# A change to a kernel

A Trainium2 kernel in raw Bass. Each change is traced through the code before it is run; then its result is given, and at the end why.

## The inputs

From the reference program:

~~~python
D_MODEL = 1024
BATCH = 1
SEQ = 512
DEPTH = 1
CHUNK = 64
QBLOCK = 128
SB_HEADS = 8
SB_HEAD_DIM = 64
SB_WIDTH = SB_HEADS * SB_HEAD_DIM
HG_HEADS = 8
HG_KDIM = 64
HG_VDIM = 64
HG_WIDTH = HG_HEADS * HG_KDIM
HG_VWIDTH = HG_HEADS * HG_VDIM
N_BRANCHES = 2
N_GROUPS = 4
EXPERTS_PER_GROUP = 4
N_EXPERTS = N_GROUPS * EXPERTS_PER_GROUP
TOP_K_INNER = 2
D_EXPERT = 512
IN_COLS = 3 * SB_WIDTH + 2 * HG_WIDTH + 2 * HG_VWIDTH + N_BRANCHES * D_MODEL
EPS = 1e-6
MEM_LEN = 256
RET_HEADS = 8
RET_DK = 64
RET_DV = 64
RET_CHUNK = 128
RET_WIDTH = RET_HEADS * RET_DV
RET_THETA_BASE = 10000.0
DIFF_HEADS = 4
DIFF_DQK = 64
DIFF_DV = 2 * DIFF_DQK
DIFF_WIDTH = DIFF_HEADS * DIFF_DV
Q_BLOCK = 128
MIX_WIDTH = RET_WIDTH + DIFF_WIDTH
RET_QK_COLS = RET_HEADS * RET_DK
DIFF_QK_COLS = DIFF_HEADS * 2 * DIFF_DQK
IN_SIZES = (RET_QK_COLS, RET_QK_COLS, RET_WIDTH, RET_WIDTH, DIFF_QK_COLS, DIFF_QK_COLS, DIFF_WIDTH)
XATTN_HEADS = 4
XATTN_DH = D_MODEL // XATTN_HEADS
def setup_inputs(seed=0):
    out = dict(first_inputs(seed))
    for name, value in second_inputs(seed + 1).items():
        if name != "x":
            out[name + "_2"] = value
    return out
def setup_inputs(seed=0):
    import zlib
    import numpy as np
    out = dict(_drawn_inputs(seed))
    spreads = {}
    factors = {'hg_norm_g': 3.816,
     'b_router_group': 3.286,
     'b_router_expert': 4.951,
     'diff_q_gain_2': 5.593,
     'diff_k_gain_2': 4.491,
     'diff_subln_2': 6.119,
     'group_scale_2': 4.301,
     'norm_x_2': 8.0,
     'norm_mem_2': 8.0,
     'xq_gain_2': 8.0,
     'xk_gain_2': 8.0,
     'norm_ffn_2': 13.956}
    for name, (base, spread) in spreads.items():
        noise = np.random.default_rng([zlib.crc32(name.encode()), seed]).standard_normal(out[name].shape)
        drawn = base * np.exp(spread * noise) if base else spread * noise
        out[name] = __import__('jax').numpy.asarray(drawn.astype(out[name].dtype))
    for name, factor in factors.items():
        out[name] = (out[name] * factor).astype(out[name].dtype)
    return out
~~~

## The kernel

This version passes the check below. Parts that the changes do not touch are left out, as marked.

~~~python
from contextlib import ExitStack
import numpy as np
import concourse.bass as bass
from concourse import mybir
F32 = mybir.dt.float32
F32R = mybir.dt.float32r
I32 = mybir.dt.int32
U8 = mybir.dt.uint8
ALU = mybir.AluOpType
ACT = mybir.ActivationFunctionType
AX = mybir.AxisListType.X
P = 128
# ... lines 13 to 16 left out
NE = 16
# ... lines 18 to 32 left out
    def then_inc(self, *_):
        return self
class Counts:
# ... lines 36 to 39 left out
    def mark(self, name, *events, by=1):
        self.n[name] = self.n.get(name, 0) + by
        for e in events:
            assert e not in self.now, e
            self.now[e] = (name, self.n[name])
        return self.sem(name), by
    def at(self, event):
        if event is None or self.known is None:
            return None, 0
        name, value = self.known[event]
# ... lines 50 to 133 left out
    def buf(self, use):
        return self.aps[self.place.get(use, 0) % len(self.aps)]
# ... lines 136 to 158 left out
def staggered(items, width, every=1):
    active, items, turn = [], list(items), 0
    while items or active:
        turn += 1
        if items and len(active) < width and turn % every == 0:
# ... lines 164 to 238 left out
def build(nc, t, force_dense=False):
    ctx = ExitStack()
    with ctx:
        _build(nc, t, ctx, force_dense)
def _build(nc, t, ctx, force_dense):
# ... lines 244 to 249 left out
    at, mark, newest = counts.at, counts.mark, counts.newest
# ... lines 251 to 324 left out
    def plan_slot(w, k0, nk, n0, n, part):
# ... lines 326 to 328 left out
        s.src = w[k0 * P:(k0 + nk) * P, n0:n0 + n].rearrange("(k p) n -> p k n", p=P)
# ... lines 330 to 448 left out
    td3 = tdram.rearrange("(i p) d -> p i d", p=P)
    rt = rest(156, 12)
    rt_at = [0]
    def rtile(*shape):
        n = int(np.prod(shape))
        a = rt[:, rt_at[0]:rt_at[0] + n]
        rt_at[0] += n
        assert rt_at[0] <= 12 * KB
        if len(shape) == 2:
            return a.rearrange("p (a b) -> p a b", b=shape[1])
        if len(shape) == 3:
            return a.rearrange("p (a b c) -> p a b c", b=shape[1], c=shape[2])
        return a
    lg, gm, ge, gs_ = rtile(NT, 20), rtile(NT), rtile(NT, 4), rtile(NT)
    prod, ein, m1, m2 = rtile(NT, 4, 4), rtile(NT, 4), rtile(NT), rtile(NT)
    fg, sel1, sel2 = rtile(NT, 4), rtile(NT, 4), rtile(NT, 4)
    fgw, sel1w, sel2w = rtile(NT), rtile(NT), rtile(NT)
    k1, k2, both, c1 = rtile(NT, 4, 4), rtile(NT, 4, 4), rtile(NT, 16), rtile(NT, 16)
    pb, cm, fl, pp, pf = rtile(NT, 16), rtile(1), rtile(1), rtile(NT, 16), rtile(NT, 2)
    w1, w2 = stat(NT), stat(NT)
    comb = stat(64).rearrange("p (i e) -> p i e", i=NT)
    mem3 = rest(168, 8).rearrange("p (i d) -> p i d", i=2)
    kn = mem3
    mT = [on_k(x[:, :]) for x in (YH, YL)]
    kTm = on_k(rest(120, 8))
    v_m = rest(128, 8).rearrange("p (i d) -> p i d", i=2)
    mscr = ring(split(rest(136, 8), 2) + scratch2,
                [("sq", "nm", 0), ("sq", "nm", 1), ("cp", "nm", 0), ("q", "nm", 0, 0), ("q", "nm", 0, 1),
                 ("cp", "nm", 1), ("q", "nm", 1, 0), ("q", "nm", 1, 1)] + [("hn", f"xk{n}", i) for n in range(2) for i in range(2)])
    NM = ("nm", 2, 2, [mem3[:, i, :] for i in range(2)], mscr, mscr, sc("nmem"), mT, stat(2), stat(2))
    xss = stat(16)
    XG = ring(split(rest(176, 8), 2), [("xg", e) for e in range(NE)])
    XT = [[on_k(XTF[:, (2 * q + n) * 4 * KB:(2 * q + n + 1) * 4 * KB]) for q in range(2)] for n in range(2)]
    AT = [[ATF[:, (2 * q + n) * 2 * KB:(2 * q + n + 1) * 2 * KB] for q in range(2)] for n in range(2)]
    SG = split(rest(184, 4), 2)
    OB = split(R1[:, 0:8 * KB], 2)
    od = odram.rearrange("(s e) d -> s e d", e=NE)
    YB = [rest(136 + 4 * i, 4) for i in range(8)]
    AD = [by4(x) for x in split(rest(136, 16), 2)]
    SGD = by4(rest(152, 8))
    xr = x1
    h2 = hT
    fgb, lamb, lp = rest(168, 4), rest(172, 1), rest(173, 1)[:, 0:128]
    gains = stat(KT)
    scratch3 = ring(split(rest(176, 16), 4), [("q", "n2", *x) for x in rows2])
    spare = split(rest(152, 16), 4)
    row, ss1, r1, ss2_, r2 = (stat(NT) for _ in range(5))
    lsum, dgain = stat(4), stat(4)
    nlam = lsum[:, 3:4]
    mixT = on_k(R1[:, :])
    dqT, dkT, dv, rqT, rkT, rv, rg = (four(k) for k in (104, 112, 136, 144, 152, 160, 168))
    w_small = rest(176, 16)
    wk_mem = split(w_small[:, 0:8 * KB], 4)
    wk = ring(wk_mem, [("hn", x, i) for x in ("dq", "dk") for i in range(NT)])
    wp = ring(split(w_small[:, 8 * KB:16 * KB], 4), [("wp", x, i) for x in ("dq", "dk", "rq", "rk") for i in range(NT)]
              + [(x, p) for p in range(4) for x in ("kz", "rST", "rsq")])
    wkr = ring(wk_mem, [("rw", p, hh) for p in range(4) for hh in range(2)])
    dss, dst_, rss = stat(64), stat(32), stat(32)
    cos, sin = by4(cc("cos")), by4(cc("sin"))
    rot = rest(192, 2)
    g_chunk = const_arrays()[2]
    up = cc("upto").unsqueeze(1).to_broadcast([P, 4, P])
    scratch4 = ring(split(rest(176, 16), 4), [("q", "n3", *x) for x in rows2] + [("sq", "n3", i) for i in range(NT)])
    ssx, rowx, qss = stat(NT), stat(NT), stat(16)
    qTx = on_k(rest(136, 16))
    wxs = ring(split(rest(160, 8), 4), [("wx", n, i) for n in range(2) for i in range(NT)])
    wxq = ring(split(rest(168, 8), 4), [("hn", f"xq{n}", i) for n in range(2) for i in range(NT)])
    wxw = ring(split(rest(104, 16), 8))
    xst = [stat(4) for _ in range(4)]
    oT = [by4(x[:, :]) for x in (OH, OL)]
    PT = [rest(152, 4), rest(156, 4)]
    scratch5 = ring(split(R1[:, 0:8 * KB], 2), norm_order("n4", NT, 2))
    tmp5 = ring(split(R1[:, 8 * KB:16 * KB], 4), [("q", "n4", *x) for x in rows2])
    N4 = ("n4", NT, 2, [xr[:, i, :] for i in range(NT)], scratch5, tmp5, sc("nffn"), h2, stat(NT), stat(NT))
    aT = [x[:, :].rearrange("p (f n) -> p f n", f=FT) for x in (AFH, AFL)]
    sgp = ring(split(R1[:, 0:16 * KB], 8), [("sg", f) for f in range(FT)])
    od3 = t["out"][0].rearrange("(i p) d -> p i d", p=P)
    def halves(src, k0):
        return [x[:, k0:k0 + 4, :] for x in src]
    class Steps:
        def __init__(self):
            self.n = 0
    def tensor(pe):
        def turn(tag, i, src, event, frees=None):
            for half in range(2):
                b, old = banks.use("main", (tag, i, half))
                pe.wait_ge(*at(event))
                pe.wait_ge(*at(old))
                for k in range(4):
                    x = pe.transpose(cols(b, k), cols(src, 4 * half + k), ident)
                ev = [(tag, "t", i, half)]
                if half and frees:
                    ev.append(("free", frees))
                x.then_inc(*mark("pe_turned", *ev))
        def turn4(b, src):
            for c in range(4):
                x = pe.transpose(cols(b, c), cols(src, c), ident)
            return x
        def seg(name, src, ready, way=""):
            c0, nk, nj, feat = SEG[name]
            bs = [banks.use("main", (way + name, j)) for j in range(nj)]
            for k in range(nk):
                c = c0 + k
                hi, lo = chunk(CHH, c), chunk(CHL, c)
                for j in range(nj):
                    b, old = bs[j]
                    if k == 0:
                        pe.wait_ge(*at(old))
                    pe.wait_ge(*at(ready(k, j)))
                    pe.wait_ge(*at((way, "lo", c)))
                    js = slice(j * P, (j + 1) * P)
                    if feat:
                        l, r = (hi[:, js], lo[:, js]), [x[:, k, :] for x in src]
                    else:
                        l, r = [x[:, k, js] for x in src], (hi, lo)
                    pe.matmul(b[:, 0:r[0].shape[1]], l[0], r[0], k == 0, False)
                    pe.matmul(b[:, 0:r[0].shape[1]], l[1], r[0], False, False)
                    m = pe.matmul(b[:, 0:r[0].shape[1]], l[0], r[1], False, k == nk - 1)
                    ev = []
                    if k == nk - 1:
                        ev.append(("full", way + name, j))
                    if j == nj - 1:
                        ev.append((way, "done", c))
                    if ev:
                        m.then_inc(*mark(way + "pe_dense", *ev))
                    yield
        def rows_of(tag):
            return lambda k, j: (tag, "lo", j, 1)
        def all_of(tag, nt=NT):
            return lambda k, j: (tag, "lo", nt - 1, 1)
        pe.wait_ge(*at("ident"))
        for i in range(NT):
            turn("n1", i, scratch1.buf(("cp", "n1", i)), ("n1", "c", i), ("cp", "n1", i))
        drain(seg("q_sb", hT, all_of("n1")))
        drain(seg("k_sb", hT, all_of("n1")))
        drain(seg("v_sb", hT, rows_of("n1")))
        def sb_item(h, i):
            pr, po, nk, dg = h // 2, 64 * (h % 2), (i + 1) * P, slice(i * P, (i + 1) * P)
            z, old = banks.use("zp", ("z", h, i))
            pe.wait_ge(*at(("q_sb", pr)))
            pe.wait_ge(*at(("k_sb", pr)))
            pe.wait_ge(*at(old))
            pe.matmul(z[:, 0:nk], q_sb[po:po + 64, pr, dg], k_sb[po:po + 64, pr, 0:nk], True, True).then_inc(
                *mark("pe_sb", ("sbz", h, i)))
            yield from pause(3 + SB[0] + SB[1])
            b, old = banks.use("tp", ("sbt", h, i))
            pe.wait_ge(*at(("sba", h, i)))
            pe.wait_ge(*at(old))
            a = sbA.buf(("sbA", h, i))
            for j in range(i + 1):
                x = pe.transpose(cols(b, j), cols(a, j), ident)
            x.then_inc(*mark("pe_sb", ("sbt", h, i), ("free", ("sbA", h, i))))
            yield from pause(1 + SB[2])
            d = sbD.buf(("sbD", h, i))
            pe.wait_ge(*at(("sbd", h, i)))
            pe.wait_ge(*at(("v_sb", i)))
            if h > 1:
                pe.wait_ge(*at(("y_sb", h - 2)))
            for j in range(i + 1):
                m = pe.matmul(psum[7][po:po + 64, dg], v_sb[:, j, h * 64:(h + 1) * 64], cols(d, j), j == 0, j == i)
            m.then_inc(*mark("pe_sb", ("sbo", h, i), ("free", ("sbD", h, i))))
        sb_gen = staggered([sb_item(h, i) for h, i in sb_items], SB[3], SB[4])
        w3 = chain(seg("q_hg", hT, all_of("n1")), seg("f_hg", hT, all_of("n1")), seg("v_hg", hT, rows_of("n1")),
                   seg("g_hg", hT, rows_of("n1")), seg("gs0", hT, all_of("n1")))
        interleave(pe.stepping(w3), sb_gen)
        drain(sb_gen)
        ends = Steps()
        def hg_begin(p):
            yield
        def hg_level(p, n):
            yield from pause(HG_LEVEL[0] + 1 + HG_LEVEL[1] if n < 7 else 3)
            if n < 7:
                l = r = KQ.buf(("K", p, n))
            else:
                l, r = k_hg[:, p, :], q_hg[:, p, :]
            for hh in range(2):
                b, old = banks.use("zp", ("hgs", p, n, hh))
# ... lines 626 to 630 left out
                ev = [("hgs", p, n, hh)]
                if hh and n < 7:
                    ev.append(("free", ("K", p, n)))
                m.then_inc(*mark("pe_hg", *ev))
            yield from pause(HG_LEVEL[2] + 1)
        def hg_end(p):
# ... lines 637 to 642 left out
            turn4(b, work.buf(("Kd", p))).then_inc(*mark("pe_hg", ("hgt", p), ("free", ("Kd", p))))
# ... lines 644 to 650 left out
                m = pe.matmul(cols(b, c), cols(kt, c), v_hg[:, c, p * P:(p + 1) * P], True, True)
            m.then_inc(*mark("pe_hg", ("hgu", p), ("free", ("Kt", p))))
            yield from pause(1 + HG_END[2])
            b, old = banks.use("op", ("hgo", p))
            q, s, sp = work.buf(("Q", p)), work.buf(("ST", p)), SCP.buf(("S", p))
            pe.wait_ge(*at(("hgc", p, 7, 1)))
            pe.wait_ge(*at(("hgv", p)))
            pe.wait_ge(*at(("v_hg", 3)))
            pe.wait_ge(*at(old))
            if p == 0:
                pe.wait_ge(*at(("y_sb", 7)))
            for c in range(4):
                if c:
                    pe.matmul(cols(b, c), cols(q, c), cols(s, c - 1), True, False)
                for hh in range(2):
                    m = pe.matmul(b[:, c * P + 64 * hh:c * P + 64 * hh + 64], sp[:, hh * 512 + c * P:hh * 512 + (c + 1) * P],
                                  v_hg[:, c, p * P + 64 * hh:p * P + 64 * hh + 64], c == 0, c == 0 or hh == 1)
            m.then_inc(*mark("pe_hg", ("hgo", p), ("free", ("S", p)), ("free", ("Q", p)), ("free", ("ST", p))))
            yield from pause(3)
            b, old = banks.use("tp", ("hgy", p))
            pe.wait_ge(*at(("hgn", p)))
            pe.wait_ge(*at(old))
            turn4(b, work.buf(("sq", p))).then_inc(*mark("pe_hg", ("hgy", p), ("free", ("sq", p))))
            yield
        hg_gen = staggered(hg_items(hg_begin, hg_level, hg_end), 4, HG_EVERY)
        interleave(seg("gs1", hT, all_of("n1")), hg_gen)
        interleave(chain(seg("gh0", hT, all_of("n1")), seg("gh1", hT, all_of("n1"))), hg_gen)
        def hg_split():
            yield from pause(4)
        def gates_on():
            while ends.n < 4:
                yield
        w3 = chain(gates_on(), *(seg(f"bs{n}", y_sb, lambda k, j: ("y_sb", 2 * k + 1)) for n in range(2)))
        hg_gen = chain(hg_gen, hg_split())
        interleave(pe.stepping(w3), hg_gen)
        pe.flush()
        drain(hg_gen)
        drain(pe.stepping(chain(*(seg(f"bh{n}", y2, lambda k, j: ("y2", k)) for n in range(2)))))
        for n in range(2):
            drain(pe.stepping(seg(f"wo{n}", mgT, lambda k, j: ("mg", k))))
        for i in range(NT):
            turn("tT", i, tn[:, i, :], ("tn", i))
        b, old = banks.use("main", "logits")
        pe.wait_ge(*at(old))
        for name in ("wr", "wr2"):
            pe.wait_ge(*at(name))
        for i in range(NT):
            pe.wait_ge(*at(("tT", "c", i, 1)))
            for k in range(KT):
                m = pe.matmul(b[:, i * 20:(i + 1) * 20], tT[:, k, i * P:(i + 1) * P], wr[:, k, :], k == 0, k == KT - 1)
        m.then_inc(*mark("pe_route", "logits"))
        b, old = banks.use("main", "ranks")
        pe.wait_ge(*at("both"))
        pe.wait_ge(*at(old))
        for i in range(NT):
            for j in range(i + 1):
                pe.matmul(b[:, i * 16:(i + 1) * 16], ones if j < i else cc("before"), both[:, j, :], j == 0, j == i)
        for j in range(NT):
            m = pe.matmul(b[:, 64:80], ones, both[:, j, :], j == 0, j == NT - 1)
        m.then_inc(*mark("pe_route", "ranks"))
        for i in range(2):
            turn("nm", i, mscr.buf(("cp", "nm", i)), ("nm", "c", i), ("cp", "nm", i))
        def k_turn(n, i):
            b, old = banks.use("tp", ("kt", n, i))
            pe.wait_ge(*at((f"xk{n}", "n", i)))
            pe.wait_ge(*at(old))
            turn4(b, kn[:, i, n * 512:(n + 1) * 512]).then_inc(*mark("pe_turned", ("kt", n, i)))
        def seg_turned(name, src, ready, then):
            at_end = SEG[name][1] - 1
            n, nj = 0, SEG[name][2]
            for _ in seg(name, src, ready):
                if n // nj == at_end:
                    pe.postpone(PD[0] + PD[1] + PD[2], lambda j=n % nj: then(j))
                n += 1
                yield
        for n in range(2):
            drain(pe.stepping(seg_turned(f"xk{n}", mT, rows_of("nm"), lambda i, n=n: k_turn(n, i))))
        pe.flush()
        def v_mem(way):
            for n in range(2):
                drain(seg(f"xv{n}", mT, rows_of("nm"), way))
        def sparse():
            def turn_x(e):
                turn("x", e, XG.buf(("xg", e)), ("xg", e), ("xg", e))
            def times(b, pairs, w0, event, *more):
                n = len(pairs)
                for k in range(0, n, 2):
                    w = w0 + k // 2
                    pe.wait_ge(*at(("wlo", w)))
                    hi, lo = wide(0, w), wide(1, w)
                    for q in range(2):
                        l = pairs[k + q]
                        pe.matmul(b, l[0], hi[:, q, :], k + q == 0, False)
                        pe.matmul(b, l[1], hi[:, q, :], False, False)
                        m = pe.matmul(b, l[0], lo[:, q, :], False, k + q == n - 1)
                    ev = [("wdone", w)] + ([event, *more] if k + 2 == n else [])
                    m.then_inc(*mark("pe_expert", *ev))
            turn_x(0)
            w = 0
            for e in range(NE + 1):
                if e < NE:
                    bg, old_g = banks.use("main", ("bg", e))
                    bu, old_u = banks.use("main", ("bu", e))
                    pairs = [[q[:, k, :] for q in XT[e % 2]] for k in range(KT)]
                    pe.wait_ge(*at(("xlo", e, 1)))
                    pe.wait_ge(*at(old_g))
                    times(bg, pairs, w, ("mg", "e", e))
                    pe.wait_ge(*at(old_u))
                    times(bu, pairs, w + 4, ("mu", "e", e))
                    w += 8
                    if e + 1 < NE:
                        turn_x(e + 1)
                if e > 0:
                    s = SG[(e - 1) % 2]
                    b, old = banks.use("tp", ("ta", e - 1))
                    pe.wait_ge(*at(("gu", e - 1)))
                    pe.wait_ge(*at(old))
                    turn4(b, s).then_inc(*mark("pe_turned", ("ta", e - 1)))
                    pairs = [[cols(q, k) for q in AT[(e - 1) % 2]] for k in range(4)]
                    for n in range(2):
                        b, old = banks.use("zp", ("down", e - 1, n))
                        pe.wait_ge(*at(("alo", e - 1)))
                        pe.wait_ge(*at(old))
                        times(b, pairs, w, ("md", e - 1, n))
                        w += 2
            v_mem("sp_")
            pe.wait_ge(*at(("full", "sp_xv1", 1)))
            pe.nop().then_inc(sem("join_pe"), 1)
        def dense():
            s0 = 0
            for e in range(NE + 1):
                if e < NE:
                    for which in range(2):
                        w = moe_slots[s0:s0 + 2]
                        s0 += 2
                        for f in range(4):
                            b, old = banks.use("main", ("dg", e, which, f))
                            pe.wait_ge(*at(old))
                            pe.wait_ge(*at(("tT", "c", NT - 1, 1)))
                            for k in range(KT):
                                pe.wait_ge(sem(f"w_land{w[k // 4].i}"), w[k // 4].landed)
                                m = pe.matmul(b, w[k // 4].ap[:, k % 4, f * P:(f + 1) * P], tT[:, k, :], k == 0, k == KT - 1)
                            m.then_inc(*mark("de_pe", ("dg", e, which, f)))
                if e > 0:
                    a = AD[(e - 1) % 2]
                    for n in range(2):
                        w = moe_slots[s0]
                        s0 += 1
                        pe.wait_ge(sem(f"w_land{w.i}"), w.landed)
                        pe.wait_ge(*at(("da", e - 1, 3)))
                        for i in range(NT):
                            b, old = banks.use("zp", ("dd", e - 1, n, i))
                            pe.wait_ge(*at(old))
                            for f in range(4):
                                m = pe.matmul(b, a[:, f, i * P:(i + 1) * P], w.ap[:, f, :], f == 0, f == 3)
                            m.then_inc(*mark("de_pe", ("dd", e - 1, n, i)))
            v_mem("de_")
            pe.wait_ge(*at(("full", "de_xv1", 1)))
            pe.nop().then_inc(sem("join_pe"), 1)
        state = banks.state()
        def again():
            banks.back_to(state)
        fork(pe, dense, sparse, again)
        banks.holder.clear()
        for i in range(NT):
            turn("n2", i, xr[:, i, :], None)
        def d_turn(x, i):
            b, old = banks.use("tp", ("tp", x, i))
            pe.wait_ge(*at((x, "n", i)))
            pe.wait_ge(*at(old))
            turn4(b, wp.buf(("wp", x, i))).then_inc(*mark("pe_turned", ("tp", x, i), ("free", ("wp", x, i))))
        for x in ("dq", "dk"):
            drain(pe.stepping(seg_turned(x, h2, rows_of("n2"), lambda i, x=x: d_turn(x, i))))
        drain(pe.stepping(seg("dv", h2, rows_of("n2"))))
        pe.flush()
        def df_item(h, i):
            nk, dg = (i + 1) * P, slice(i * P, (i + 1) * P)
            for c in range(2):
                b, old = banks.use("zp", ("dz", h, i, c))
                pe.wait_ge(*at(("dkT", NT - 1)))
                pe.wait_ge(*at(old))
                cs = slice(64 * c, 64 * c + 64)
                pe.matmul(b[:, 0:nk], dqT[cs, h, dg], dkT[cs, h, 0:nk], True, True).then_inc(
                    *mark("pe_df", ("dz", h, i, c)))
            yield from pause(DF[0] + DF[1] + DF[2] + DF[3])
            b, old = banks.use("tp", ("dt", h, i))
            w0 = wk.buf(("E", h, i, 0))
            pe.wait_ge(*at(("dfa", h, i)))
            pe.wait_ge(*at(old))
            for j in range(i + 1):
                x = pe.transpose(cols(b, j), cols(w0, j), ident)
            x.then_inc(*mark("pe_df", ("dt", h, i), ("free", ("E", h, i, 0))))
            yield from pause(DF[4])
            b, old = banks.use("op", ("do", h, i))
            w = wk.buf(("dT", h, i))
            pe.wait_ge(*at(("dfT", h, i)))
            pe.wait_ge(*at(("dv", i)))
            pe.wait_ge(*at(old))
            for j in range(i + 1):
                m = pe.matmul(b[:, 0:P], cols(w, j), dv[:, j, h * P:(h + 1) * P], j == 0, j == i)
            m.then_inc(*mark("pe_df", ("do", h, i), ("free", ("dT", h, i))))
# ... lines 852 to 871 left out
        def rt_item(p):
# ... lines 873 to 913 left out
            turn4(b, wp.buf(("rsq", p))).then_inc(*mark("pe_rt", ("ry", p), ("free", ("rsq", p))))
# ... lines 915 to 919 left out
        for i in range(NT):
            turn("n3", i, xr[:, i, :], ("x3", i, 1))
        def q_turn(n, i):
# ... lines 923 to 925 left out
            turn4(b, wxs.buf(("wx", n, i))).then_inc(*mark("pe_turned", ("qt", n, i), ("free", ("wx", n, i))))
# ... lines 927 to 969 left out
        for i in range(NT):
            turn("n4", i, scratch5.buf(("cp", "n4", i)), ("n4", "c", i), ("cp", "n4", i))
# ... lines 972 to 978 left out
    def scalar(act):
# ... lines 980 to 1004 left out
        def evac_to(name, dst, at_, event, scale=1.0, after=None):
            def evac(j):
                act.wait_ge(*at(("full", name, j)))
                act.wait_ge(*at(after))
                act.copy(dst[:, at_ + j, :], banks.ap((name, j)), scale=scale).then_inc(
                    *mark("act_evac", (event, at_ + j), ("free", (name, j))))
            return evac
        def squares(tag, n, src, ring_, ss, event):
            b = ring_.buf(("sq", tag, n))
            act.wait_ge(*at(event))
            act.wait_ge(*at(ring_.old(("sq", tag, n))))
            act.activation(b, src, ACT.Square, accum=ss[:, n:n + 1]).then_inc(
                *mark("act_norm", (tag, "sq", n), ("free", ("sq", tag, n))))
        def hi_of(tag, i, half, src, dst):
            act.wait_ge(*at((tag, "g", i, half)))
            act.copy(dst[:, 4 * half:4 * half + 4, i * P:(i + 1) * P], by4(src[:, 0:512])).then_inc(
# ... lines 1021 to 1041 left out
        def head_squares(name, i, src, ring_):
# ... lines 1043 to 1045 left out
            act.activation(q[:, 0:512], src, ACT.Square).then_inc(*mark("act_norm", (name, "sq", i)))
        act.dma_start(smalls[:, :], t["smalls"]).then_inc(*mark("d_s", "smalls", by=16))
        act.dma_start(x3[:, 0, :], xd[:, 0, :]).then_inc(*mark("d_x0", ("x", 0), by=16))
        act.dma_start(ident, t["consts"][:, 0:P]).then_inc(*mark("d_id", "ident", by=16))
        for i in range(1, NT):
            act.dma_start(x3[:, i, :], xd[:, i, :]).then_inc(*mark(f"d_x{i}", ("x", i), by=16))
        act.dma_start(consts[:, P:cn], t["consts"][:, P:cn]).then_inc(*mark("d_c", "consts", by=16))
        act.dma_start(masks_f, t["masks"]).then_inc(*mark("d_m", "masks_f", by=16))
# ... lines 1054 to 1096 left out
        for made, event, dst in (("qc", "qh", q_hg), ("gc", "gh", g_hg)):
            for i in range(4):
                act.wait_ge(*at((made, i)))
                act.activation(dst[:, i, :], dst[:, i, :], ACT.Silu).then_inc(*mark("act_hg", (event, i)))
# ... lines 1101 to 1137 left out
        def gates_on():
            while ends.n < 4:
                yield
            for first, made, event, dst in ((0, "gsc", "sigs", sig_s), (2 * KT, "ghc", "sigh", sig_h)):
                for f in range(KT):
                    def sig(made=made, event=event, dst=dst, f=f):
                        act.wait_ge(*at((made, f)))
                        act.activation(dst[:, f, :], dst[:, f, :], ACT.Sigmoid).then_inc(*mark("act_evac", (event, f)))
# ... lines 1146 to 1152 left out
        act.dma_start(xb, xd).then_inc(*mark("d_x2", "xb", by=16))
# ... lines 1154 to 1166 left out
        act.dma_start(g2b, t["ln2_row"].to_broadcast([P, D])).then_inc(*mark("d_g2", "g2b", by=16))
# ... lines 1168 to 1172 left out
        act.dma_start(wr[:, :, 0:4], t["w_router_group"][0].rearrange("(k p) n -> p k n", p=P)).then_inc(*mark("d_wr", "wr", by=16))
        act.dma_start(wr[:, :, 4:20], t["w_router_expert"][0].rearrange("(k p) n -> p k n", p=P)).then_inc(*mark("d_wr2", "wr2", by=16))
        act.dma_start(bias[:, 0:4], t["b_router_group"].to_broadcast([P, 4])).then_inc(*mark("d_br", "br", by=16))
        act.dma_start(bias[:, 4:20], t["b_router_expert"].to_broadcast([P, 16])).then_inc(*mark("d_br2", "br2", by=16))
        for i in range(NT):
            act.wait_ge(*at(("tn", i)))
            act.dma_start(td3[:, i, :], tn[:, i, :]).then_inc(*mark(f"d_t{i}", ("td", i), by=16))
# ... lines 1180 to 1188 left out
        act.dma_start(mem3, t["mem_2"][0].rearrange("(i p) d -> p i d", p=P)).then_inc(*mark("d_mem", "mem", by=16))
# ... lines 1190 to 1202 left out
        def sparse():
# ... lines 1204 to 1223 left out
            for e in range(NE + 1):
                if e < NE:
                    times(w, 4)
                    act.wait_ge(*at(("mg", "e", e)))
                    act.wait_ge(*at(("ta", e - 2) if e > 1 else None))
# ... lines 1229 to 1234 left out
                if e > 0:
                    act.wait_ge(*at(("ta", e - 1)))
                    act.wait_ge(*at(("md", e - 3, 1) if e > 2 else None))
                    act.copy(AT[(e - 1) % 2][0], banks.ap(("ta", e - 1))).then_inc(*mark("sp_act", ("ahi", e - 1)))
# ... lines 1239 to 1247 left out
                    act.dma_start(od[:, e - 1, :], O).then_inc(*mark(f"d_od{e % 2}", ("od", e - 1), by=16))
# ... lines 1249 to 1265 left out
        act.dma_start(fgb, t["final_g"].to_broadcast([P, D])).then_inc(*mark("d_fg", "fgb", by=16))
        act.dma_start(lamb, t["diff_lambda_2"].to_broadcast([P, 256])).then_inc(*mark("d_lam", "lamb", by=16))
# ... lines 1268 to 1341 left out
        def split_to(k, event):
            act.wait_ge(*at(event))
# ... lines 1344 to 1410 left out
    def vector(dve):
# ... lines 1412 to 1462 left out
        def head_norm(name, i, dst, ss, nh, w, ring_, after=None, by=None):
# ... lines 1464 to 1466 left out
            if by is None:
                x = dve.tensor_copy(dst, b)
            else:
                dve.wait_ge(*at(by[1]))
                x = dve.ts(dst, b, by[0], None, ALU.mult)
# ... lines 1472 to 1571 left out
        def hg_end(p):
# ... lines 1573 to 1587 left out
            for c in range(3):
                for hh in range(2):
# ... lines 1590 to 1597 left out
                    ev = [("hgv", p), ("free", ("hgu", p))] if (c, hh) == (2, 1) else []
                    x.then_inc(*mark("dve_hg", ("hgv", p, c, hh), *ev))
# ... lines 1600 to 1680 left out
        def first_of(o, w, src, top):
            own(dve.tt(o, src, over(top), ALU.is_equal))
# ... lines 1683 to 1721 left out
        own(dve.ts(fl, cm, -1.0 if force_dense else float(CAP), None, ALU.is_gt))
# ... lines 1723 to 1728 left out
        def k_turned(n, i):
            b = banks.ap(("kt", n, i))
            dve.wait_ge(*at(("kt", n, i)))
            for hh in range(2):
                ev = [("kt", n, i, "out"), ("free", ("kt", n, i))] + (["kT"] if (n, i) == (1, 1) else [])
# ... lines 1734 to 1736 left out
            x.then_inc(*mark("dve_norm", *ev))
# ... lines 1738 to 1746 left out
        def sparse():
# ... lines 1748 to 1767 left out
            for e in range(NE + 1):
# ... lines 1769 to 1778 left out
                if e > 0:
                    A = AT[(e - 1) % 2]
                    dve.wait_ge(*at(("ahi", e - 1)))
                    dve.tt(A[1], banks.ap(("ta", e - 1)), A[0].bitcast(F32), ALU.subtract).then_inc(
                        *mark("sp_dve", ("alo", e - 1), ("free", ("ta", e - 1))))
# ... lines 1784 to 1797 left out
        def dense():
            def give_back(n, event):
                dve.wait_ge(*at(event))
# ... lines 1801 to 1935 left out
        def rt_item(p):
# ... lines 1937 to 1947 left out
            for c in range(3):
                for hh in range(2):
# ... lines 1950 to 1957 left out
                    ev = [("free", ("ru", p))] if (c, hh) == (2, 1) else []
                    x.then_inc(*mark("dve_rt", ("rst", p, c, hh), *ev))
# ... lines 1960 to 1987 left out
        def add_to_x(name, event, after):
            def evac_of(n):
                def evac(i):
# ... lines 1991 to 1993 left out
                    dve.tt(xs, banks.ap((f"{name}{n}", i)), xs, ALU.add).then_inc(
                        *mark("dve_evac", (event, i, n), ("free", (f"{name}{n}", i))))
# ... lines 1996 to 2091 left out
    def gpsimd(pool):
        def rstd(r, ss, n, count, event, made):
            pool.wait_ge(*at(event))
# ... lines 2095 to 2157 left out
        pool.dma_start(tab[0:2048].rearrange("(s e) o -> s (e o)", e=NE), zer).then_inc(*mark("d_z", "tab0", by=16))
# ... lines 2159 to 2163 left out
        for i in range(NT):
            for c in range(2):
                n = 2 * i + c
                pool.scatter(tab, pos_i[:, n:n + 1], ids_i[:, i:i + 1]).then_inc(*mark(f"d_sc{n}", ("sc", n), by=16))
        for n in range(8):
            pool.wait_ge(*at(("sc", n)))
        pool.dma_start(idx_i[:, :], tab[0:2048].rearrange("(s e) o -> s (e o)", e=NE)).then_inc(*mark("d_idx", "idx", by=16))
        def gather(e):
# ... lines 2172 to 2174 left out
            pool.wait_ge(*at(XG.old(("xg", e))))
            pool.gather(XG.buf(("xg", e)), tdram, idx_i[:, e:e + 1]).then_inc(*mark(f"d_xg{e % 2}", ("xg", e), by=16))
# ... lines 2177 to 2182 left out
        def sparse():
# ... lines 2184 to 2188 left out
            for n in range(8):
                pool.gather(YB[n], odram, pos_i[:, n:n + 1]).then_inc(*mark(f"d_y{n}", ("yg", n), by=16))
            pool.wait_ge(*at(("yg", 7)))
            pool.nop().then_inc(sem("join_pool"), 1)
        def dense():
            pool.wait_ge(*at(("xg", 0)))
            pool.wait_ge(*at(("xg", 1)))
# ... lines 2196 to 2238 left out
    def sync(sp):
        for s in slots:
# ... lines 2241 to 2247 left out
                for i in range(NT):
                    sp.wait_ge(*at(("x", i)))
            sp.dma_start(s.ap, s.src).then_inc(sem(f"w_land{s.i}"), 16)
        for n in range(2):
            for i in range(NT):
                sp.wait_ge(*at(("out", i, n)))
                sp.dma_start(od3[:, i, n * 512:(n + 1) * 512], xr[:, i, n * 512:(n + 1) * 512]).then_inc(
                    *mark(f"d_out{n}{i}", ("stored", i, n), by=16))
        for n in range(2):
            for i in range(NT):
                sp.wait_ge(*at(("stored", i, n)))
    def hg_items(begin, level, end):
        items = []
        for p in range(4):
            items.append(begin(p))
            items += [level(p, n) for n in range(8)]
            items.append(end(p))
        return items
    def fork(eng, dense, sparse, again):
        eng.wait_ge(*at("flag"))
        seen = dict(eng.seen)
        if eng.e is None:
            dense()
            again()
            sparse()
        else:
            flag = eng.e.value_load(flag_i[0:1, 0:1])
            with eng.e.If(flag > 0):
                dense()
            again()
            eng.seen = dict(seen)
            with eng.e.Else():
                sparse()
        eng.seen = seen
        for name in ("pe", "dve", "act", "pool"):
            eng.wait_ge(sem("join_" + name), 1)
    def begin():
        banks.begin()
        for r in rings:
            r.begin()
    begin()
    for program in (tensor, scalar, vector, gpsimd, sync):
        program(Eng(None))
    counts.again()
    begin()
    block = ctx.enter_context(nc.Block())
    @block.tensor
    def _(e):
        tensor(Eng(e))
    @block.scalar
    def _(e):
        scalar(Eng(e))
    @block.vector
    def _(e):
        vector(Eng(e))
    @block.gpsimd
    def _(e):
        gpsimd(Eng(e))
    @block.sync
    def _(e):
        sync(Eng(e))
_WHOLE = ["x", "w_in", "w_branch_sb", "w_branch_hg", "w_out", "w_router_group", "w_router_expert",
          "b_router_group", "b_router_expert", "w_exp_gate", "w_exp_up", "w_exp_down", "mem_2", "w_in_2",
          "w_out_2", "xq_2", "xkv_2", "xo_2", "w_gate_2", "w_up_2", "w_down_2"]
def layout(inputs):
    def col(v, n):
        return np.asarray(v).reshape(n, P).T
    g64 = {k: np.asarray(inputs[k]).reshape(64, 1) for k in ("diff_q_gain_2", "diff_k_gain_2")}
    lbl = np.asarray(inputs["hg_lb_logits"])
    parts = [col(inputs["ln1_g"], 8), col(inputs["ln2_g"], 8), col(inputs["hg_norm_g"], 4), col(lbl[0], 4),
             col(lbl[1], 4), col(inputs["norm_mix_2"], 8), np.concatenate([g64["diff_q_gain_2"]] * 2),
             np.concatenate([g64["diff_k_gain_2"]] * 2), col(inputs["diff_subln_2"], 1),
             col(inputs["group_scale_2"], 8), col(inputs["norm_x_2"], 8), col(inputs["norm_mem_2"], 8),
             col(inputs["xq_gain_2"], 2), col(inputs["xk_gain_2"], 2), col(inputs["norm_ffn_2"], 8),
             col(inputs["final_g"], 8)]
    arrays = {k: np.ascontiguousarray(inputs[k]) for k in _WHOLE}
    arrays["smalls"] = np.ascontiguousarray(np.concatenate(parts, axis=1))
    arrays["ln2_row"] = np.ascontiguousarray(np.asarray(inputs["ln2_g"]).reshape(1, D))
    arrays["final_g"] = np.ascontiguousarray(np.asarray(inputs["final_g"]).reshape(1, D))
    arrays["diff_lambda_2"] = np.ascontiguousarray(np.asarray(inputs["diff_lambda_2"]).reshape(1, 256))
    c, m, _ = const_arrays()
    arrays["consts"], arrays["masks"] = c, m
    return arrays
def make(nc, arrays, force_dense=False):
    t = {k: nc.dram_tensor(f"in_{k}", a.shape, mybir.dt.from_np(a.dtype), kind="ExternalInput").ap()
         for k, a in arrays.items()}
    t["out"] = nc.dram_tensor("out_0_dram", (1, S_LEN, D), F32, kind="ExternalOutput").ap()
    build(nc, t, force_dense)
def kernel(**inputs):
    import concourse.bacc as _bacc
    from concourse.bass_utils import run_bass_kernel_spmd as _run
    nc = _bacc.Bacc("TRN2", target_bir_lowering=False, num_devices=1)
    arrays = layout(inputs)
    make(nc, arrays)
    r = _run(nc, [{f"in_{k}": a for k, a in arrays.items()}], core_ids=[0])
    return r.results[0]["out_0_dram"]
~~~

## The check

Each version is built for the chip and then run in the instruction-level simulator with its race detector on. The run must end, and the outputs must be finite and agree with the reference within bounds. A version can fail by a data race, a semaphore race, a deadlock, NaN or inf, wrong values, a read of memory that it has not written, or a refusal by the build. The simulator fills memory that was never written with NaN and refuses most reads of bytes that still belong to an earlier tile.

## Change 1, to the kernel above

~~~diff
--- before.py
+++ after.py
@@ -2328,7 +2328,7 @@
     c, m, _ = const_arrays()
     arrays["consts"], arrays["masks"] = c, m
     return arrays
-def make(nc, arrays, force_dense=False):
+def make(nc, arrays, force_dense=True):
     t = {k: nc.dram_tensor(f"in_{k}", a.shape, mybir.dt.from_np(a.dtype), kind="ExternalInput").ap()
          for k, a in arrays.items()}
     t["out"] = nc.dram_tensor("out_0_dram", (1, S_LEN, D), F32, kind="ExternalOutput").ap()
~~~

### Trace

1. The diff has one hunk. The default of `make`'s parameter changes from `force_dense=False` to `force_dense=True`. No buffer, bank, semaphore, tag, shape or index is edited. `kernel` calls `make(nc, arrays)` with no third argument, so the new default is what reaches `build(nc, t, force_dense)`, then `_build`.

2. Where is the flag used? The only printed use is `own(dve.ts(fl, cm, -1.0 if force_dense else float(CAP), None, ALU.is_gt))`. The comparison constant goes from CAP to -1.0. The operand form is unchanged: one fp32 immediate, `is_gt`, the same `fl` and `cm`. The Trainium skill's page on scalar operands says an instruction immediate is fp32, so -1.0 is as legal as CAP.

3. What value does `fl` take? `cm` is `rtile(1)`. The matmul into `b[:, 64:80]` sums `ones` times `both[:, j, :]` for j = 0 to 3, which gives the total count per expert, and `cm` is by its place the maximum of those (its line is left out). Counts are at least 0, so `cm > -1` is 1. With 512 tokens and two picks each, the total is 1024 over 16 experts, so the maximum is at least 64. The flag is 1 on every input.

4. Which branch runs? In `fork`, `flag = eng.e.value_load(flag_i[0:1, 0:1])`, then `with eng.e.If(flag > 0): dense()` and `Else: sparse()`. Every forking engine reads the same word after `eng.wait_ge(*at("flag"))`, so all take dense. Both branches were already built in the passing version: the planning pass with `eng.e is None` runs `dense(); again(); sparse()`, and the second pass emits both. So instruction count, space and semaphore plan are the same as before, and a build refusal has no new cause.

5. Does the dense tensor branch finish? It walks e = 0 to 16. At e = 0 it takes `moe_slots[0:2]`, then `[2:4]`, for gate and up. At e = 1 it takes slots 4 to 7, then two for the down product of expert 0. Expert 15's down slots come at e = 16, so the total is 16 × 4 + 16 × 2 = 96. Sparse uses w steps of 4 + 4 + 2 + 2 = 12 per expert, each covering two k chunks, so 24 chunks against dense's 6 slots of four chunks: also 24. The counts agree.

6. Who frees the weight slots in dense? The `sync` loop issues `sp.dma_start(s.ap, s.src)` under waits in left-out lines 2241 to 2247, and dense vector has `def give_back(n, event)`, waiting on an event. The sync engine does not fork, so its waits must be met by either branch; `give_back` is plainly the dense side of that. Its body is left out.

7. Do semaphores used after the fork reach the same values? Dense marks go to `de_pe`, and `v_mem("de_")` marks `de_pe_dense`; sparse marks go to `pe_expert` and `sp_pe_dense`, but `turn_x` and `("ta", e)` mark `pe_turned`, which later code also uses: `turn("n2", ...)` marks it too. In sparse, `pe_turned` rises by 2 × 16 + 16 = 48. Would dense leave later waits on `pe_turned` 48 short? The counts come from the planning pass, where both bodies are walked, so the later events would carry the sparse amount. A hang would follow unless something makes it up. `again()` here only restores `banks`. The `Eng` and `mark` lines are partly left out, and whether `fork`'s dense path catches up, in `give_back` or elsewhere, is not printed for the tensor engine: its dense body ends with `v_mem("de_")`, a wait and `pe.nop().then_inc(sem("join_pe"), 1)`.

8. Correction to step 7's open point: can the printed dense body add 48 to `pe_turned`? The tensor body is printed in full, and contains no such increment. `mark` returns `self.sem(name), by`, a plain increment with `by=1`. After the fork, `turn("n2", i, ...)` marks `("n2", "t", i, half)` with `self.n["pe_turned"]`, a count including sparse's 48. The readers wait by `at`, whose end is left out (lines 50 on), as is `self.sem`. The waiter of `("n2","t",0,0)` would need 48 more than arrives, unless another engine's dense body adds to that semaphore. `give_back(n, event)` has a count `n` and an event, a shape that fits raising a semaphore by n on an event, so it could be that balancing; its lines are hidden.

9. Which reading stands? The parameter `force_dense` runs through `build`, `_build` and `make` expressly to choose this branch, and the sparse arm increments `xg`, `pe_turned` and `sp_*` names. Dense gpsimd does wait `("xg", 0)` and `("xg", 1)`, the two gathers issued before the fork, so the untaken gathers are accounted for and XG's bytes are settled before `AD` and others reuse the region.

10. Dense memory: `AD` is `rest(136, 16)`, `SGD` `rest(152, 8)`; `YB` covers 136 to 168 and is sparse-only. `v_m` at 128 to 136 and `kTm` at 120 to 128 do not meet them. `mscr` over 136 to 152 is last read by the PE's turn of `nm`, before dense begins on PE; `xv` products need `mT` only. PSUM banks come from `banks.use` with waits on `old`, and `banks.holder.clear()` follows the four join waits.

11. Values: dense computes all experts in plain fp32 operands with weights from `comb`, so the mixture is the same as top-2 routing without dropping tokens, and at least as accurate as the split hi/lo sparse products.

12. Weighing: the one serious risk is a hang from the `pe_turned` shortfall of step 8, met at the first `n2` wait, if the hidden lines do not balance it. The dense branch is a complete fallback with matched slot counts, own semaphore names and joins, and `give_back` has the form of that balancing. The forecast is a pass; the riskiest access is dense's reuse of 136 to 160 as `AD` and `SGD`, closed on the gather side by `pool.wait_ge(*at(("xg", 1)))`.

Verdict before the run: it passes the check (chance of passing: 77 in 100).

### Result

The version deadlocked.

~~~text
DeadlockException: Deadlock detected!
simulate(): machine quiescent with 67 timeline(s) still parked — deadlock:
  core 0 I-12177: parked on SemWait { wait: SyncWait { sync_type: semaphore, id: 158, ant_name: Some("dve_norm"), wait_mode: sem_ge_imm, wait_value: Some(38), wait_reg: None }, receive_overhead_ns: 8 }
  core 0 I-15769: parked on SemWait { wait: SyncWait { sync_type: semaphore, id: 100, ant_name: Some("pe_turned"), wait_mode: sem_ge_imm, wait_value: Some(73), wait_reg: None }, receive_overhead_ns: 7 }
[cut]
~~~

## Trying a fix

Steps 7 and 8 found it. `pe_turned` stands at 8 + 8 + 4 + 4 = 24 before the fork; sparse's 48 make `("n2", "t", 0, 0)` number 73, the parked wait. Dense must add 48 unmarked. The `dve_norm` 38 wait is likely downstream; the message is cut.

~~~diff
--- before.py
+++ after.py
@@ -807,4 +807,6 @@
             v_mem("de_")
             pe.wait_ge(*at(("full", "de_xv1", 1)))
+            for _ in range(3 * NE):
+                pe.nop().then_inc(sem("pe_turned"), 1)
             pe.nop().then_inc(sem("join_pe"), 1)
         state = banks.state()
~~~

Dense now raises `pe_turned` from 24 to 72 before `join_pe`, so the first `n2` turn gives 73. The wait on `de_xv1` orders the 48 increments after every earlier turn, which keeps older waits safe. `mark` is not called, so the planned counts stay. Apart from the joins, the printed sparse bodies raise no other semaphore that printed later code shares. The remaining risk is a like shortfall or a reuse of memory in left-out dense code. Chance of passing: 77 in 100.

The patched version passed the check.

The run confirms that the 48 increments end the deadlock with the change kept and outputs within bounds; it was not on a chip. It did not take the sparse arm, which the patch leaves alone and which supplies its own 48. The patch cures the fault by adding 48 `nop`s to the dense arm and adds no wait. That the `dve_norm` wait was downstream was a guess at left-out lines; the pass bears it out.

## Why change 1 failed

A planned count that `again()` does not put back is the sum over both arms, because `fork` walks `dense()`, `again()` and `sparse()` when `eng.e is None`, while a run executes one arm. A semaphore that one arm alone raises and later code waits on is therefore right only after that arm. The rule comes from the code. The original kernel has the same lines; the sparse arm, taken on the test's inputs, protected them. A chip would hang too: the Trainium skill's page on debugging hangs lists unsatisfiable semaphore waits as a usual cause (not run there).

The trace in hindsight. Steps 7 and 8 found the cause, with the right 48, and quoted the marks. The failure starts at the end of step 8 and runs through steps 9 and 12. Step 8 supposed that `def give_back(n, event)` "could be that balancing", and step 12 made that supposition the ground for a pass. Only its signature and a wait were shown, and step 6 had already given the same function another job, freeing weight slots. The patched version passes with those 48 increments added in tensor's dense arm, so nothing else was supplying them.

Step 9's argument that `force_dense` exists "expressly to choose this branch" shows intent, not that the branch was ever run. Counting the marks before the fork and setting the planned value beside tensor's fully printed `dense`, which has no `pe_turned` increment, would have made a hang the likelier forecast.

Step 4 concluded that the semaphore plan is unchanged. That is true of the plan, but the increments executed do change with the branch. Step 11's claims about precision and `comb` rest on no printed dense vector lines and are not established by the trace. Step 10's claim that `mscr` is "last read by the PE's turn of `nm`" is not established either: the printed `mscr` list ends with `("hn", f"xk{n}", i)` uses, which come after that turn. Steps 9 and 12 also tie `pool.wait_ge(*at(("xg", 1)))` to the wrong bytes. The gathers write `XG` at `rest(176, 8)`, which meets neither `AD` at `rest(136, 16)` nor `SGD` at `rest(152, 8)`, so that wait closes nothing for the reuse of 136 to 160.

To carry over. When a change sends execution down the other arm of a runtime branch whose semaphore values were planned over both arms, list each semaphore that either arm increments and later code waits on. Check that the arm now taken supplies the full planned count.
